# A change to a kernel

A Trainium2 kernel in Tile. Each change is traced through the code before it is run; then its result is given, and at the end why.

## The inputs

From the reference program:

~~~python
D_MODEL = 1024
BATCH = 1
SEQ = 512
DEPTH = 2
CHUNK = 64
Q_BLOCK = 128
MEM_LEN = 256
N_MIXERS = 2
ROPE_THETA = 500000.0
LN_EPS = 1e-5
DEEPNORM_ALPHA = (2.0 * DEPTH) ** 0.25
DEEPNORM_BETA = (8.0 * DEPTH) ** -0.25
DIFF_HEADS = 8
DIFF_HEAD_DIM = 64
DIFF_ROPE_DIM = DIFF_HEAD_DIM // 4
MLA_HEADS = 8
MLA_Q_RANK = 256
MLA_KV_RANK = 256
MLA_ROPE_DIM = 32
MLA_NOPE_DIM = 96
MLA_V_DIM = 128
IDX_HEADS = 16
IDX_DIM = 64
IDX_ROPE_DIM = IDX_DIM // 4
IDX_TOPK_MAX = 256
MEM_HEADS = 4
MEM_HEAD_DIM = D_MODEL // MEM_HEADS
N_GROUPS = 4
EXPERTS_PER_GROUP = 4
N_EXPERTS = N_GROUPS * EXPERTS_PER_GROUP
EXPERT_TOP_K = 2
EXPERT_FF = 512
N_DIFF_LAYERS = (DEPTH + 1) // 2
N_DSA_LAYERS = DEPTH // 2
kernel_name = "hybrid_diff_dsa_hmoe_deepnorm_encoder"
~~~

The reference program's inputs, by name, type and shape:

~~~text
x: float32 [1, 512, 1024]
mem: float32 [1, 256, 1024]
positions: int32 [1, 512]
a_w_in: float32 [1, 1024, 3072]
a_lambda: float32 [1, 4, 64]
a_subln_g: float32 [1, 128]
a_w_out: float32 [1, 1024, 1024]
b_w_in: float32 [1, 1024, 624]
b_q_norm_g: float32 [1, 256]
b_kv_norm_g: float32 [1, 256]
b_w_uq: float32 [1, 256, 1024]
b_w_qidx: float32 [1, 256, 1024]
b_w_uk: float32 [1, 8, 256, 96]
b_w_uv: float32 [1, 8, 256, 128]
b_w_out: float32 [1, 1024, 1024]
mem_w_kv: float32 [1024, 2048]
xa_w_q: float32 [2, 1024, 1024]
xa_w_out: float32 [2, 1024, 1024]
moe_w_group: float32 [2, 1024, 4]
moe_b_group: float32 [2, 4]
moe_w_expert: float32 [2, 1024, 16]
moe_b_expert: float32 [2, 16]
moe_w_gate: float32 [2, 16, 1024, 512]
moe_w_up: float32 [2, 16, 1024, 512]
moe_w_down: float32 [2, 16, 512, 1024]
ln_g: float32 [2, 3, 1024]
ln_b: float32 [2, 3, 1024]
~~~

## The kernel

This version passes the check below. Parts that the changes do not touch are left out, as marked.

~~~python
import math
import re
from contextlib import ExitStack
import numpy as np
import concourse.bass as bass
import concourse.tile as tile
from concourse import mybir
from concourse._compat import with_exitstack
from concourse.masks import make_identity
F32 = mybir.dt.float32
F32R = mybir.dt.float32r
F16 = mybir.dt.float16
BF16 = mybir.dt.bfloat16
I32 = mybir.dt.int32
AF = mybir.ActivationFunctionType
ALU = mybir.AluOpType
AX = mybir.AxisListType
ENG = mybir.EngineType
P = 128
D = 1024
S = 512
NT = S // P
MEM = 256
NE = 16
CHUNK = 64
EPS = 1e-5
ALPHA = (2.0 * 2) ** 0.25
NEG = -1.0e30
TOPK = 128
CAP = 128
NONE = 600
BIG = 4096.0
NX = 6
S0 = 2
DBL = (5, 11)
HP = 400
FILL = [["q2"], ["v1", "q3"], ["q4"], ["v2", "q5"], ["m0", "q6"], ["v3", "q7"], ["m1", "m2"], ["m3"]]
NFIRST = 3
RING = 7
EX = 8
XN = 57
DSA0 = ("P0", "P1", "F0 P2", "F1 P3")
DSA = ("F2 q0 F3 q1 s0 s1 q2 s2 q3 s3 u0 u1 u2 u3 "
       "k0 k1 k2 k3 k4 k5 k6 k7 v0 v1 v2 v3 x1 a0 x2 a1 x3 a2 a3")
LNS = 768
TG = 2
TLNS = 1024
TMAN = {mybir.EngineType.DVE}
SCT = 4
WB = 6
RB = 3
TWO_PI = 2.0 * math.pi
# ... lines 53 to 55 left out
RMAGIC = 1.5 * 2.0 ** 23
PI_IN = 3.1415925
IF_ENG = [ENG.PE, ENG.DVE, ENG.Activation, ENG.Pool, ENG.SP]
@with_exitstack
def encoder(ctx: ExitStack, tc: tile.TileContext, I, out):
    nc = tc.nc
    const = ctx.enter_context(tc.tile_pool(name="const", bufs=1))
    sb = ctx.enter_context(tc.tile_pool(name="sb", bufs=2))
    ps = ctx.enter_context(tc.tile_pool(name="ps", bufs=2, space=bass.MemoryType.PSUM))
    dr = ctx.enter_context(tc.tile_pool(name="dr", bufs=1, space=bass.MemoryType.DRAM))
    def mm(name):
        return ps.tile([P, 512], F32, tag="mm", name=name, bufs=2)
    def tp(name):
        return ps.tile([P, 512], F32, tag="tp", name=name, bufs=2)
    def sc2(name):
        return ps.tile([P, 1024], F32, tag="sc", name=name, bufs=2)
    BUFS = dict(a=3, b=2, c=2, d=2, e=2, f=2, g=2)
    def t4(tag, name, shape=None, dtype=F32):
        return sb.tile(shape or [P, 1024], dtype, tag=tag, name=name, bufs=BUFS[tag])
    def t2(tag, name, shape=None, dtype=F32):
        return sb.tile(shape or [P, 512], dtype, tag=tag, name=name, bufs=BUFS[tag])
    def act8(name, shape, dtype=F32R):
        return sb.tile(shape, dtype, tag="act", name=name, bufs=8)
    def w8(name, shape, dtype=F32R):
        return sb.tile(shape, dtype, tag="W", name=name, bufs=WB)
    def r8(name, shape):
        return sb.tile(shape, F32, tag="R", name=name, bufs=RB)
    class Tall:
        def __init__(self, name, dtype=F32R):
            self.t = [act8(f"{name}{q}", [P, 4, S], dtype) for q in range(2)]
        def __call__(self, k, c=slice(0, S)):
            return self.t[k // 4][:, k % 4, c]
    def small(name, shape, dtype=F32, bufs=2):
        return sb.tile(shape, dtype, tag="_" + re.sub(r"\d+", "", name), name=name, bufs=bufs)
    ctx.enter_context(tc.manual_schedule(engines={ENG.SP, ENG.Pool}))
    ident = const.tile([P, P], F32, name="ident")
    make_identity(nc, ident)
    junk = const.tile([P, 1024], BF16, name="junk")
    iota = sb.tile([P, P], F32, tag="e", name="iotaw", bufs=BUFS["e"])
    nc.gpsimd.iota(iota, pattern=[[1, P]], base=0, channel_multiplier=0, allow_small_or_imprecise_dtypes=True)
    iota16 = const.tile([P, P], F16, name="iota16")
    nc.vector.tensor_copy(iota16, iota)
    pidx = const.tile([P, 1], F32, name="pidx")
    nc.gpsimd.iota(pidx, pattern=[[0, 1]], base=0, channel_multiplier=1, allow_small_or_imprecise_dtypes=True)
    tokm = const.tile([P, NT], F16, name="tokm")
    tokf = const.tile([P, NT], F32, name="tokf")
# ... lines 102 to 104 left out
    tokp = const.tile([P, NT, 3], F32, name="tokp")
# ... lines 106 to 109 left out
    iotab = const.tile([P, P], F32, name="iotab")
    nc.vector.tensor_scalar(iotab, iota, BIG, None, op0=ALU.add)
    tri = const.tile([P, P], BF16, name="tri")
    nc.vector.tensor_scalar(tri, iota, pidx, None, op0=ALU.is_gt)
    iota_w = iota
    iota = const.tile([P, NE], F32, name="iota")
    nc.vector.tensor_copy(iota, iota_w[:, 0:NE])
    ones_b = const.tile([P, P], BF16, name="ones_b")
    nc.vector.memset(ones_b, 1.0)
    mrow = const.tile([1, P], BF16, name="mrow")
    nc.vector.memset(mrow[:, 0:CHUNK], NEG)
    nc.vector.memset(mrow[:, CHUNK:P], 0.0)
    mcol = const.tile([1, P], BF16, name="mcol")
    nc.vector.memset(mcol[:, 0:CHUNK], 0.0)
    nc.vector.memset(mcol[:, CHUNK:P], 1.0)
    posi = const.tile([P, NT], I32, name="posi")
    nc.gpsimd.dma_start(posi, I["positions"].rearrange("o (t p) -> p (o t)", p=P))
    CS = const.tile([P, NT, 32], F32, name="CS")
    SN = const.tile([P, NT, 32], F32, name="SN")
    CSD = const.tile([P, NT, 16], F32, name="CSD")
    SND = const.tile([P, NT, 16], F32, name="SND")
    def rope_tables():
        fr = const.tile([P, 16], F32, name="fr")
# ... lines 133 to 135 left out
        posf = const.tile([P, NT], F32, name="posf")
# ... lines 137 to 157 left out
    def rsqrt(x, n, name, mul, add):
# ... lines 159 to 173 left out
        return y
    def wsplit(raw, hi, lo, scale=None, chunks=1):
        if scale is None:
            n = raw.shape[1] // chunks
            for c in (slice(j * n, j * n + n) for j in range(chunks)):
                nc.scalar.activation(hi[:, c], raw[:, c], AF.Copy)
                nc.vector.tensor_tensor(lo[:, c], raw[:, c], hi[:, c].bitcast(F32), op=ALU.subtract)
        else:
            for k in range(raw.shape[1]):
                nc.scalar.activation(hi[:, k], raw[:, k], AF.Copy, scale=scale(k))
                nc.vector.scalar_tensor_tensor(lo[:, k], raw[:, k], scale(k), hi[:, k].bitcast(F32),
                                               op0=ALU.mult, op1=ALU.subtract)
        return hi, lo
    class Stream:
        def __init__(self):
            self.units, self.raw, self.n = [], {}, 0
        def add(self, name, src, shape=(P, 8, 256), scale=None, alloc=w8, depth=RB):
            loads = src if callable(src) else (lambda raw: [(raw, src)])
            self.units.append((name, loads, list(shape), scale, alloc, depth))
        def ahead(self, depth, q=nc.sync):
            for m in range(self.n, min(self.n + depth, len(self.units))):
                if m not in self.raw:
                    nm, loads, shape, _, alloc, _ = self.units[m]
                    self.raw[m] = r8(f"{nm}r", shape)
                    for sl, src in loads(self.raw[m]):
                        q.dma_start(sl, src)
        def get(self, name, chunks=1):
            n = self.n
            nm, _, shape, scale, alloc, depth = self.units[n]
            assert nm == name, (nm, name)
            self.ahead(1)
            W = wsplit(self.raw[n], alloc(name + "h", shape), alloc(name + "l", shape), scale, chunks)
            self.n += 1
            self.ahead(depth)
            return W
    U = Stream()
    def ts(t):
        return slice(t * P, (t + 1) * P)
    def mm3(o, terms):
        n = len(terms)
        for i, (lh, ll, rh, rl) in enumerate(terms):
            nc.tensor.matmul(o, lh, rh, start=i == 0, stop=False)
            nc.tensor.matmul(o, lh, rl, start=False, stop=False)
            nc.tensor.matmul(o, ll, rh, start=False, stop=i == n - 1)
    def split_evac(hi, lo, src):
        nc.scalar.activation(hi, src, AF.Copy)
        nc.vector.tensor_sub(lo, src, hi.bitcast(F32))
    def to_T(src, hT, t, name, halves=False):
        if halves:
            pts = [mm(f"{name}{q}") for q in range(2)]
# ... lines 224 to 237 left out
    def rope(dst, src, cs, sn, n, half, name):
        c = cs.unsqueeze(1).to_broadcast([P, n, 2 * half])
        t1 = small("rpa", [P, n, 2 * half], bufs=1)
        t2 = small("rpb", [P, n, 2 * half], bufs=1)
        nc.vector.tensor_tensor(t1, src, c, op=ALU.mult)
        nc.vector.tensor_tensor(t2[:, :, 0:half], src[:, :, half:],
                                sn[:, 0:half].unsqueeze(1).to_broadcast([P, n, half]), op=ALU.mult)
        nc.vector.tensor_tensor(t2[:, :, half:], src[:, :, 0:half],
                                sn[:, half:].unsqueeze(1).to_broadcast([P, n, half]), op=ALU.mult)
        nc.vector.tensor_tensor(dst, t1, t2, op=ALU.add)
    def load_gb(i, j, q=nc.gpsimd):
        g = t4("a", f"g{i}{j}")
        q.dma_start(g, I["ln_g"][i, j].partition_broadcast(P))
        b = t4("a", f"b{i}{j}")
        q.dma_start(b, I["ln_b"][i, j].partition_broadcast(P))
        return g, b
    def ln_stats(hx, sums, name, eps=EPS):
        nmu = small(name + "m", [P, 1])
        if len(sums) == 2:
            nc.vector.tensor_scalar(nmu, sums[0], sums[1], -1.0 / D, op0=ALU.add, op1=ALU.mult)
        else:
            nc.vector.tensor_scalar(nmu, sums[0], -1.0 / D, None, op0=ALU.mult)
        ss = small(name + "s", [P, 1])
        nc.scalar.activation(junk, hx, AF.Square, bias=nmu, accum_out=ss)
        return nmu, rsqrt(ss, 1, name, 1.0 / D, eps)
    def ln_scale(hx, nmu, gb):
        nc.vector.scalar_tensor_tensor(hx, hx, nmu, gb[0], op0=ALU.add, op1=ALU.mult)
    last_shift = [None]
    def ln_shift(hx, rstd, gb, n=LNS):
        c = slice(0, n)
        last = nc.vector.scalar_tensor_tensor(hx[:, c], hx[:, c], rstd, gb[1][:, c], op0=ALU.mult, op1=ALU.add)
        if n < D:
            c = slice(n, D)
            nc.gpsimd.tensor_scalar(hx[:, c], hx[:, c], rstd, None, op0=ALU.mult)
            nc.gpsimd.tensor_tensor(hx[:, c], hx[:, c], gb[1][:, c], op=ALU.add)
        last_shift[0] = last
    def out_proj(oT, src, ij, name, after, R=None, pre=None):
# ... lines 275 to 277 left out
        for hf in range(2):
            W = [U.get(f"{name}w{hf}{q}") for q in range(2)]
# ... lines 280 to 299 left out
    def reload(src, name, tags="abcd", q=nc.gpsimd, t0=0):
        hx = []
        for t, tag in enumerate(tags, t0):
            x = t4(tag, f"{name}{t}")
            q.dma_start(x, src[ts(t), :])
            hx.append(x)
        return hx
    def diff_attention(x_ap):
        w_in = I["a_w_in"][0]
        hT = (Tall("xTh"), Tall("xTl"))
# ... lines 310 to 325 left out
        nlam = const.tile([P, 1], F32, name="nlam")
# ... lines 327 to 333 left out
        def qk_proj(h):
            W = U.get(f"wqk{h}") if h else W0
# ... lines 336 to 368 left out
        def v_proj(g):
            W = U.get(f"wv{g}")
            vs[g] = t4("b", f"V{g}", [P, NT, 256])
            for th in range(2):
                pv = mm(f"pv{g}{th}")
                for u in range(2):
                    c = ts(2 * th + u)
                    mm3(pv[:, u * 256:(u + 1) * 256],
                        [(hT[0](k, c), hT[1](k, c), W[0][:, k, :], W[1][:, k, :]) for k in range(8)])
                nc.any.tensor_copy(vs[g][:, 2 * th:2 * th + 2, :], pv.rearrange("p (u n) -> p u n", u=2))
        def attend(h):
            V = vs[h // 2][:, :, ts(h % 2)]
            Q, K = qkT[h][:, 0], qkT[h][:, 1]
# ... lines 382 to 434 left out
    mk_d = dr.tile([4, P, 2, MEM], F32, name="mk_d")
    mv_d = dr.tile([4, P, 2, MEM], F32, name="mv_d")
    memT = []
    def mem_T():
        mh = w8("memTh", [P, 8, MEM])
        ml = w8("memTl", [P, 8, MEM])
        for u in range(2):
            mt = t4("d", f"mem{u}")
            nc.sync.dma_start(mt, I["mem"][0, u * P:(u + 1) * P, :])
            pt = sc2(f"mT{u}")
            for k in range(8):
                nc.tensor.transpose(pt[:, k * P:(k + 1) * P], mt[:, k * P:(k + 1) * P], ident)
            v = pt.rearrange("p (k n) -> p k n", k=8)
            split_evac(mh[:, :, ts(u)], ml[:, :, ts(u)], v)
        memT.extend([mh, ml])
    def mem_kv(h):
# ... lines 451 to 453 left out
        W = U.get(f"mwk{h}")
# ... lines 455 to 462 left out
        W = U.get(f"mwv{h}")
# ... lines 464 to 471 left out
    def mem_attention(i, hT):
        oT = (Tall(f"xoTh{i}"), Tall(f"xoTl{i}"))
        Qs = {}
        def q_proj(h):
            nm = f"{i}{h}"
            W = U.get(f"xwq{nm}")
            Q = Qs[h] = t4("a", f"xQ{nm}", [P, 2, S])
            o = [mm(f"xq{nm}{dt}") for dt in range(2)]
            for hf in range(2):
                c = slice(hf * 256, hf * 256 + 256)
                for dt in range(2):
                    mm3(o[dt][:, c], [(W[0][:, k, ts(dt)], W[1][:, k, ts(dt)], hT[0](k, c), hT[1](k, c))
                                      for k in range(8)])
            for dt in range(2):
                nc.any.tensor_copy(Q[:, dt, :], o[dt])
        def attend(h):
            nm = f"{i}{h}"
            Q = Qs[h]
# ... lines 490 to 528 left out
    h_d = dr.tile([S, D], F32, name="h_d")
    acc_d = dr.tile([S, D], F32, name="acc_d")
# ... lines 531 to 554 left out
        pt = tp(f"hTf{nm}")
# ... lines 556 to 569 left out
    def router_logits(R, t, stats):
        lg, rc = R["lg"][:, t, :], R["c"]
        nc.vector.scalar_tensor_tensor(lg, rc[:, 0:20], stats[0], lg, op0=ALU.mult, op1=ALU.add)
        nc.vector.tensor_tensor(lg, lg, R["lp"][:, 0:20], op=ALU.add)
        nc.vector.scalar_tensor_tensor(lg, lg, stats[1], rc[:, 20:40], op0=ALU.mult, op1=ALU.add)
    def router(i, R):
        lg = R["lg"]
        V = nc.vector
        n_ = [0]
        def T(shape, dtype=F32):
            n_[0] += 1
            if shape[1:] == [NT, NE] and dtype == F32:
                return sb.tile(shape, dtype, tag="rt", name=f"rt{i}_{n_[0]}", bufs=12)
            return sb.tile(shape, dtype, tag=f"rt{n_[0]}", name=f"rt{i}_{n_[0]}", bufs=1)
        def bc(x, n):
            return x.unsqueeze(2).to_broadcast([P, NT, n])
        def first(val, mx, n):
            m = T([P, NT, n])
            V.tensor_tensor(m, val, bc(mx, n), op=ALU.is_lt)
            V.scalar_tensor_tensor(m, m, 1000.0, iota[:, 0:n].unsqueeze(1).to_broadcast([P, NT, n]),
                                   op0=ALU.mult, op1=ALU.add)
            ix = T([P, NT])
            V.tensor_reduce(ix, m, axis=AX.X, op=ALU.min)
            oh = T([P, NT, n])
            V.tensor_tensor(oh, iota[:, 0:n].unsqueeze(1).to_broadcast([P, NT, n]), bc(ix, n), op=ALU.is_equal)
            return ix, oh
# ... lines 596 to 600 left out
        _, gsel = first(g, gm, 4)
# ... lines 602 to 614 left out
        sel = T([P, NT, 16])
        V.tensor_tensor(sel, oh1, oh2, op=ALU.add)
# ... lines 617 to 627 left out
        V.scalar_tensor_tensor(posm, pre, BIG, sel, op0=ALU.add, op1=ALU.mult)
# ... lines 629 to 707 left out
        V.tensor_reduce(xs, xm, axis=AX.X, op=ALU.add)
        V.tensor_scalar(xs, xs, float(NE - 1), None, op0=ALU.min)
        ex = T([P, NE])
        V.tensor_tensor(ex, exc, srv, op=ALU.subtract)
# ... lines 712 to 720 left out
    def expert_units(i, e):
        def w(nm):
            a = I["moe_w_" + nm][i]
            return a[e] if isinstance(e, int) else a[bass.ds(e, 1)].rearrange("o a b -> (o a) b")
        us = []
        for nm in ("gate", "up"):
            for kh in range(2):
                us.append((w(nm)[kh * 512:(kh + 1) * 512, :].rearrange("(k p) f -> p k f", p=P), [P, 4, 512]))
        for q in range(2):
            us.append((w("down")[q * 256:(q + 1) * 256, :].rearrange("(k p) f -> p k f", p=P), [P, 2, 1024]))
        return us
    last_ix = [None]
    def slot_tokens(pos, nm):
        o = tp(f"pi{nm}")
        for t in range(NT):
            oh = sb.tile([P, P], F16, tag="oh", name=f"oh{nm}{t}", bufs=2)
            nc.vector.tensor_scalar(oh, iota16, pos[:, t:t + 1], None, op0=ALU.is_equal)
            nc.tensor.matmul(o[:, 0:1], oh, tokm[:, t:t + 1], start=t == 0, stop=t == NT - 1)
        idx = small(f"ix{nm}", [P, 1], I32)
        last_ix[0] = nc.vector.tensor_scalar(idx, o[:, 0:1], float(NONE), None, op0=ALU.add)
        return idx
    def slot_rows(who, cv, e, base, nm):
        pw = small(f"pw{nm}", [P, NT, 8], bufs=3)
        pv = small(f"pv{nm}", [P, NT, 8], bufs=2)
        pb = small(f"pb{nm}", [P, NT, 6], BF16, bufs=3)
        for k, o in enumerate((pw, pv)):
            nc.vector.scalar_tensor_tensor(o, who[k].unsqueeze(2).to_broadcast([P, NT, 8]), e, cv[k],
                                           op0=ALU.is_equal, op1=ALU.mult)
# ... lines 749 to 751 left out
        for t in range(NT):
            oh.append(sb.tile([P, P], BF16, tag="ohf", name=f"oh{nm}{t}", bufs=4))
# ... lines 754 to 757 left out
        return pw, pb, oh
    def slot_sums(rows, nm):
        o = tp(f"pi{nm}")
        for t in range(NT):
            nc.tensor.matmul(o[:, 0:6], rows[2][t], rows[1][:, t, :], start=t == 0, stop=t == NT - 1)
        return o
    def slot_out(rows, o, nm):
        sw = small(f"sw{nm}", [P, 2], bufs=8)
        nc.vector.tensor_reduce(sw, o[:, 0:6].rearrange("p (a b) -> p a b", a=2), axis=AX.X, op=ALU.add)
        idx = small(f"sx{nm}", [P, 1], I32, bufs=8)
        nc.vector.tensor_scalar(idx, sw[:, 1:2], float(NONE), None, op0=ALU.add)
        return idx, sw[:, 0:1], rows[0]
    def slots(who, cv, e, base, nm):
        rows = slot_rows(who, cv, e, base, nm)
        return slot_out(rows, slot_sums(rows, nm), nm)
    def gather_begin(nm):
        x = t4("a", f"xg{nm}")
        nc.gpsimd.memset(x, 0.0)
        return x
    def gather(idx, x):
        nc.gpsimd.indirect_dma_start(out=x, out_offset=None, in_=h_d[:, :],
                                     in_offset=bass.IndirectOffsetOnAxis(ap=idx[:, 0:1], axis=0),
                                     bounds_check=S - 1, oob_is_err=False)
    def turn_mm(x, nm):
        pt = sc2(f"xgT{nm}")
        for k in range(8):
            nc.tensor.transpose(pt[:, ts(k)], x[:, ts(k)], ident)
        return pt.rearrange("p (k n) -> p k n", k=8)
    def turn_out(pt, nm, both=None):
        if both is None:
            both = (t4("b", f"xh{nm}", [P, 8, P], F32R), t4("c", f"xl{nm}", [P, 8, P], F32R))
        split_evac(both[0], both[1], pt)
        return both
    def ff_in(o, kh, xT, W):
        for k in range(4):
            a = 4 * kh + k
            for j, (l, r) in enumerate(((0, 0), (0, 1), (1, 0))):
                nc.tensor.matmul(o, xT[l][:, a, :], W[r][:, k, :], start=a == j == 0, stop=a == 7 and j == 2)
    def hid_T(hid, nm):
        pt = tp(f"hT{nm}")
        for f in range(4):
            nc.tensor.transpose(pt[:, ts(f)], hid[:, ts(f)], ident)
        return pt
    def hid_split(pt, nm, tag="e"):
        hs = [t2(tag, f"hs{v}{nm}", [P, 512], F32R) for v in "hl"]
        split_evac(hs[0], hs[1], pt)
        return hs
    def put_back(py, ix, sw, nm):
        y = t4("d", f"y{nm}")
        nc.scalar.activation(y, py, AF.Copy, scale=sw)
        nc.gpsimd.indirect_dma_start(out=acc_d[:, :], out_offset=bass.IndirectOffsetOnAxis(ap=ix[:, 0:1], axis=0),
                                     in_=y, in_offset=None, bounds_check=S - 1, oob_is_err=False,
                                     compute_op=ALU.add)
    def down_part(q, py, hs, Dq, halves=(0, 1)):
        for f in range(2):
            for n in halves:
                c = slice(n * 512, (n + 1) * 512)
                for k, (a, b) in enumerate(((0, 0), (0, 1), (1, 0))):
                    nc.tensor.matmul(py[:, c], hs[a][:, ts(2 * q + f)], Dq[b][:, f, c], start=q == f == k == 0,
                                     stop=q == f == 1 and k == 2)
    def moe_order():
        order = []
        for p in range(NE):
            down = [(p - 1, 4), (p - 1, 5)] if p else []
            into = [(p, j) for j in range(4)]
            order += into + down if p + 1 < NE else into[:2] + down + into[2:] + [(p, 4), (p, 5)]
        return order
    ORDER = moe_order()
    def ring_slot(n):
        return n if n < XN else n + 1
    PERM, XU = {}, {}
    def moe(i, R, before, after, first):
        rt = router(i, R)
        xg, xT = {}, {}
        blocks = {p: ([p, NE + DBL.index(p)] if p in DBL else [p]) for p in range(NE)}
        for v in range(2):
            xg[v] = gather_begin(f"{i}_{v}")
        posm = next(rt)
        SX = {}
        def rows(v):
            p = v if v < NE else DBL[v - NE]
            return slot_rows(who, cv, prm[:, p:p + 1], None if v < NE else float(CAP), f"{i}_{v}")
        def block(j):
            nm = f"{i}_x{j}"
            ix, sw, _ = slots(who, cv, xtra["e"][:, j:j + 1], xtra["b"][:, j:j + 1], nm)
            nc.gpsimd.memset(XG, 0.0)
            gather(ix, XG)
            turn_out(turn_mm(XG, nm), nm, XT)
            ev = nc.values_load(xtra["ei"][0:1, j:j + 1], engines=[ENG.SP], min_val=0, max_val=NE - 1)
            us = expert_units(i, ev)
            def W(q):
                src, shape = us[q]
                hi, lo, raw = [t.rearrange("p (a b) -> p a b", a=shape[1]) for t in X + [XR]]
                nc.sync.dma_start(raw, src)
                nc.scalar.activation(hi, raw, AF.Copy)
                nc.vector.tensor_tensor(lo, raw, hi.bitcast(F32), op=ALU.subtract)
                return hi, lo
            pg, pu = mm(f"pg{nm}"), mm(f"pu{nm}")
            hid = t2("f", f"hid{nm}")
            for kh in range(2):
                ff_in(pg, kh, XT, W(kh))
            nc.scalar.activation(hid, pg, AF.Silu)
            for kh in range(2):
                ff_in(pu, kh, XT, W(2 + kh))
            nc.vector.tensor_tensor(hid, hid, pu, op=ALU.mult)
            hs = hid_split(hid_T(hid, nm), nm, "g")
            py = sc2(f"py{nm}")
            for q in range(2):
                down_part(q, py, hs, W(4 + q))
            put_back(py, ix, sw, nm)
        def extra(j):
            with tc.If(nx > j):
                block(j)
                if j + 1 < NX:
                    extra(j + 1)
        def last_select():
            sel = t2("g", f"bsel{i}", [P, S], F32R)
            ix = small(f"lx{i}", [P, 1])
            nc.vector.tensor_copy(ix, SX[NE - 1][0])
            for t in range(NT):
                nc.vector.tensor_scalar(sel[:, ts(t)], iota16, float(t * P), ix, op0=ALU.add, op1=ALU.is_equal)
            return sel, SX[NE - 1][2]
        unit = dict(enumerate(first))
        made = [len(first)]
        used = [0]
        def refill(slot):
            while made[0] < len(ORDER) and ring_slot(made[0]) <= slot + RING:
                n = made[0]
                if n == XN and not X:
                    X.extend((act8, w8)[n % 7 % 2](f"X{i}{k}", [P, 2048]) for k in range(2))
                    if slot + RING == n:
                        return
                p, j = ORDER[n]
                unit[n] = U.get(f"mw{i}_{p}_{j}")
                made[0] += 1
        def take(p, j):
            n = used[0]
            assert ORDER[n] == (p, j), (ORDER[n], p, j)
            used[0] += 1
            return unit.pop(n), ring_slot(n)
        X = []
        pg, pu, hid, pt, hs, py, R_ = {}, {}, {}, {}, {}, {}, {}
        def name(v):
            return f"{i}_{v}"
        def way_in(o, cur, p, j):
            W, n = take(p, j)
            for v in cur:
                if j % 2 == 0:
                    o[v] = mm(f"p{'gu'[j // 2]}{name(v)}")
                ff_in(o[v], j % 2, xT[v], W)
            return n
        def way_down(p):
            for q in range(2):
                W, n = take(p, 4 + q)
                for v in blocks[p]:
                    if q == 0:
                        py[v] = sc2(f"py{name(v)}")
                    down_part(q, py[v], hs[v], W)
                if q:
                    for v in blocks[p]:
                        put_back(py.pop(v), *SX[v][:2], name(v))
                yield n
        def turn(v):
            pt = turn_mm(xg.pop(v), name(v))
            return lambda: xT.__setitem__(v, turn_out(pt, name(v)))
        with tc.manual_schedule(engines={ENG.PE, ENG.Activation, ENG.DVE}):
            for v in range(S0):
                gather(slot_tokens(posm[:, :, v], name(v)), xg[v])
                if v == 0:
                    refill(3 - RING)
            turn(0)()
            prm, PERM[i] = next(rt)
            refill(4 - RING)
            who, cv = next(rt)
            refill(6 - RING)
            for p in range(NE):
                cur, nxt = blocks[p], blocks.get(p + 1, [])
                new = blocks.get(p + 2, []) + (list(range(S0)) if p == 0 else [])
                for v in new:
                    if v >= S0:
                        xg[v] = gather_begin(name(v))
                refill(way_in(pg, cur, p, 0))
                n = way_in(pg, cur, p, 1)
                for v in cur:
                    hid[v] = t2("f", f"hid{name(v)}")
                    nc.scalar.activation(hid[v], pg.pop(v), AF.Silu)
                refill(n)
                for v in new:
                    R_[v] = rows(v)
                    if len(new) > 1:
                        SX[v] = slot_out(R_[v], slot_sums(R_[v], name(v)), name(v))
                if p + 1 == NE:
                    for n in way_down(p - 1):
                        refill(n)
                refill(way_in(pu, cur, p, 2))
                n = way_in(pu, cur, p, 3)
                for v in new:
                    if v not in SX:
                        pt[v] = slot_sums(R_[v], name(v))
                for v in cur:
                    nc.vector.tensor_tensor(hid[v], hid[v], pu.pop(v), op=ALU.mult)
                    xT.pop(v)
                for v in new:
                    if v not in SX:
                        SX[v] = slot_out(R_[v], pt.pop(v), name(v))
                    if v >= S0:
                        gather(SX[v][0], xg[v])
                for v in nxt[:1]:
                    done = turn(v)
                    refill(n)
                    done()
                if not nxt:
                    refill(n)
                if p == 2:
                    xtra = next(rt)
                if 0 < p < NE - 1:
                    down = way_down(p - 1)
                    refill(next(down))
                    n = next(down)
                for v in nxt[1:]:
                    turn(v)()
                pts = [hid_T(hid[v], name(v)) for v in cur]
                for k, v in enumerate(cur):
                    hs[v] = hid_split(pts[k], name(v), "eg"[k])
                if 0 < p < NE - 1:
                    refill(n)
                if p == 4:
                    nx = nc.values_load(xtra["n"][0:1, 0:1], engines=IF_ENG, min_val=0, max_val=NX)
                if p + 3 == NE:
                    sel, wsel = last_select()
                if p == EX:
                    XG = gather_begin(f"{i}_x")
                    XT = (t4("b", f"Xh{i}", [P, 8, P], F32R), t4("c", f"Xl{i}", [P, 8, P], F32R))
                    XR = r8(f"XR{i}", [P, 2048])
                    extra(0)
        nm = name(NE - 1)
        hT = hs[NE - 1]
        W = [take(NE - 1, 4 + q)[0] for q in range(2)]
        hx = reload(acc_d, f"mhx{i}", "aaab")
        gb = (t4("c", f"mg{i}"), t4("b", f"mb{i}"))
        nc.sync.dma_start(gb[0], I["ln_g"][i, 2].partition_broadcast(P))
        if i == 0:
            U.ahead(RB)
        nc.sync.dma_start(gb[1], I["ln_b"][i, 2].partition_broadcast(P))
        py = sc2(f"py{nm}")
        yh, yl = (t4("d", f"by{v}{i}", [P, D], F32R) for v in "hl")
        down_part(0, py, hT, W[0])
        for n in range(2):
            c = slice(n * 512, (n + 1) * 512)
            down_part(1, py, hT, W[1], (n,))
            with tc.high_priority(offset=HP):
                split_evac(yh[:, c], yl[:, c], py[:, c])
        before()
        sums, nmu, ss = (small(f"m{v}{i}", [P, NT]) for v in "snq")
        def add(t):
            pc = sc2(f"pc{nm}{t}")
            for n in range(2):
                c = slice(n * 512, (n + 1) * 512)
                nc.tensor.matmul(pc[:, c], sel[:, ts(t)], yh[:, c], start=True, stop=False)
                nc.tensor.matmul(pc[:, c], sel[:, ts(t)], yl[:, c], start=False, stop=True)
            nc.vector.scalar_tensor_tensor(hx[t], pc, wsel[:, t, 1:2], hx[t], op0=ALU.mult, op1=ALU.add,
                                           accum_out=sums[:, t:t + 1])
            nc.vector.tensor_scalar(nmu[:, t:t + 1], sums[:, t:t + 1], -1.0 / D, None, op0=ALU.mult)
            nc.scalar.activation(junk, hx[t], AF.Square, bias=nmu[:, t:t + 1], accum_out=ss[:, t:t + 1])
# ... lines 1022 to 1035 left out
    def dsa(hT, W3):
# ... lines 1037 to 1041 left out
        widx = const.tile([P, NT, 16], F32, name="widx")
        pbs = {}
        def compress_mm(t):
            c = ts(t)
            pb = pbs[t] = sc2(f"bp{t}")
            p1, p2 = pb[:, 0:512], pb[:, 512:624]
            for j, W in enumerate(W3[0:2]):
                mm3(p1[:, j * 256:(j + 1) * 256],
                    [(hT[0](k, c), hT[1](k, c), W[0][:, k, :], W[1][:, k, :]) for k in range(8)])
            mm3(p2, [(hT[0](k, c), hT[1](k, c), W3[2][0][:, k, :], W3[2][1][:, k, :]) for k in range(8)])
# ... lines 1052 to 1106 left out
        def qi(t):
            if "qi" not in W2:
                with tc.issue_after(last_shift[0].ins):
                    W2["qi"] = U.get("bwqi")
            qproj(W2["qi"], t, 16, 8, CSD, SND, qiT, "qi")
        def uq(t):
            if "uq" not in W2:
                W2["uq"] = U.get("bwuq")
            qproj(W2["uq"], t, 8, 16, CS, SN, qT, "uq")
# ... lines 1116 to 1144 left out
        def uk(h):
            if "uk" not in W2:
                W2["uk"] = U.get("bwuk")
            Wuk = W2["uk"]
            o = mm(f"bk{h}")
            nc.tensor.matmul(o, emb, krT, start=True, stop=False)
            for k in range(2):
                for a, b in ((0, 0), (0, 1), (1, 0)):
                    nc.tensor.matmul(o, Wuk[a][:, k, h, :], cT[b][:, 2 + k, :], start=False,
                                     stop=k == 1 and a == 1)
            nc.scalar.activation(kT(h), o, AF.Copy)
        V = []
# ... lines 1157 to 1171 left out
        def topk(t):
            m = masks[t]
            for r in range(TOPK // 8):
                m8 = small(f"m8{t}{r}", [P, 8], bufs=4)
                nc.vector.max(m8, m)
                nc.vector.match_replace(out=m, in_to_replace=m8, in_values=m, imm_value=3.0e8 * NEG)
            nc.vector.tensor_scalar(m, m, 3.0e8 * NEG, NEG, op0=ALU.not_equal, op1=ALU.mult)
# ... lines 1179 to 1222 left out
        def run(order):
            for st in order.split():
                steps[st[0]](int(st[1:]))
        return run, oT
    gsub = const.tile([P, 1], F32, name="gsub")
    gq = const.tile([P, 2], F32, name="gq")
    gkv = const.tile([P, 2], F32, name="gkv")
    def plan():
        def k256(ap, c):
            return ap[:, c:c + 256].rearrange("(k p) n -> p k n", p=P)
        def k2(ap):
            return ap.rearrange("(k p) n -> p k n", p=P)
        w_in = I["a_w_in"][0]
        def qk(h):
            def loads(raw):
                return [(raw[:, :, ts(j)],
                         w_in[:, j * D + h * P:j * D + (h + 1) * P].rearrange("(k p) n -> p k n", p=P))
                        for j in range(2)]
            U.add(f"wqk{h}", loads)
        def v(g):
            U.add(f"wv{g}", k256(w_in, 2 * D + g * 256))
        def m(h):
            U.add(f"mwk{h}", k256(I["mem_w_kv"], h * 256))
            U.add(f"mwv{h}", k256(I["mem_w_kv"], D + h * 256))
        for f in ["q0", "v0", "q1"] + sum(FILL, []):
            dict(q=qk, v=v, m=m)[f[0]](int(f[1]))
        def proj(name, ap, scale=None):
            for hf in range(2):
                for q in range(2):
                    U.add(f"{name}w{hf}{q}", k256(ap, hf * 512 + q * 256), scale=scale)
        def bq(k):
            return gq[:, k:k + 1]
        def bkv(k):
            return gkv[:, k:k + 1]
        def heads(ap, w):
            def loads(raw):
                if w < P:
                    nc.gpsimd.memset(raw[:, :, :, 0:P - w], 0.0)
                return [(raw[:, k, :, P - w:], ap[:, ts(k), :].rearrange("h p n -> p h n")) for k in range(2)]
            return loads
        for i in range(2):
            if i == 0:
                proj("op0", I["a_w_out"][0], lambda k: gsub)
            else:
# ... lines 1267 to 1269 left out
                U.add("bwr", w_b[:, 512:624].rearrange("(k p) n -> p k n", p=P), (P, 8, 112),
                      alloc=lambda name, shape: t4("d", name, shape, F32R))
                U.add("bwqi", k2(I["b_w_qidx"][0]), (P, 2, D), bq)
                U.add("bwuq", k2(I["b_w_uq"][0]), (P, 2, D), bq)
# ... lines 1274 to 1279 left out
            for n, (p, j) in enumerate(ORDER):
                def loads(raw, i=i, p=p, j=j):
                    if (i, p) not in XU:
                        e = p
                        if p >= S0:
                            e = nc.values_load(PERM[i][0:1, p:p + 1], engines=[ENG.SP], min_val=0, max_val=NE - 1)
                        XU[i, p] = expert_units(i, e)
                    return [(raw, XU[i, p][j][0])]
                free = ORDER.index((S0, 0)) if n < RING else len(ORDER)
                U.add(f"mw{i}_{p}_{j}", loads, (P, 4, 512) if j < 4 else (P, 2, 1024),
                      alloc=(act8, w8)[ring_slot(n) % 7 % 2], depth=min(RB - (XN <= n < XN + 2), free - n - 1))
    plan()
    nc.gpsimd.dma_start(gsub, I["a_subln_g"].rearrange("o d -> d o"))
    nc.gpsimd.dma_start(gq, I["b_q_norm_g"].rearrange("o (k p) -> p (o k)", p=P))
    nc.gpsimd.dma_start(gkv, I["b_kv_norm_g"].rearrange("o (k p) -> p (o k)", p=P))
    x_ap = I["x"][0]
    h2_d = dr.tile([S, D], F32, name="h2_d")
    oT = diff_attention(x_ap)
    nl = 2
    for i in range(nl):
        hT = (Tall(f"hTh{i}"), Tall(f"hTl{i}"))
        def after0(t, h):
            nc.gpsimd.dma_start(h_d[ts(t), :], h)
            to_T(h, hT, t, f"hT{i}{t}")
        out_proj(oT, h2_d if i else x_ap, (i, 0), f"op{i}", after0)
        oT = mem_attention(i, hT)
        R = router_begin(i)
        def after1(t, h):
            nc.gpsimd.dma_start(h_d[ts(t), :], h)
            nc.sync.dma_start(acc_d[ts(t), :], h)
        first = []
        def pre(t):
            if t < NFIRST:
                first.append(U.get(f"mw{i}_{ORDER[t][0]}_{ORDER[t][1]}"))
        out_proj(oT, h_d, (i, 1), f"xp{i}", after1, R, pre)
        gT, W3, D3 = [], [], []
        def before():
            if i + 1 < nl:
                gT.extend([Tall("gTh"), Tall("gTl")])
                W3.extend(U.get(n, SCT) for n in ("bwq", "bwkv"))
                D3.extend(dsa(gT, W3))
        def after2(t, h):
            if i + 1 == nl:
                nc.sync.dma_start(out[0, ts(t), :], h)
            else:
                nc.sync.dma_start(h2_d[ts(t), :], h)
                to_T(h, gT, t, f"gT{i}{t}", True)
                if t == 0:
                    W3.append(U.get("bwr", SCT))
                D3[0](DSA0[t])
# ... lines 1330 to 1333 left out
_INS = ["x", "mem", "positions", "a_w_in", "a_lambda", "a_subln_g", "a_w_out",
# ... lines 1335 to 1338 left out
_OUTS = [((1, 512, 1024), "float32")]
def kernel(**inputs):
# ... lines 1341 to 1344 left out
    for name in _INS:
        a = np.ascontiguousarray(inputs[name])
        arrays[f"in_{name}_dram"] = a
        aps[name] = nc.dram_tensor(f"in_{name}_dram", a.shape, mybir.dt.from_np(a.dtype), kind="ExternalInput").ap()
    outs = [nc.dram_tensor(f"out_{i}_dram", shape, mybir.dt.from_np(np.dtype(d)), kind="ExternalOutput").ap()
# ... lines 1350 to 1355 left out
~~~

## The check

Each version is built for the chip and then run in the instruction-level simulator with its race detector on. The run must end, and the outputs must be finite and agree with the reference within bounds. A version can fail by a data race, a semaphore race, a deadlock, NaN or inf, wrong values, a read of memory that it has not written, or a refusal by the build. The simulator fills memory that was never written with NaN and refuses most reads of bytes that still belong to an earlier tile. Tile gives a tile its slot at its first write; tiles of one tag take their slots in the order in which the code first writes them, while other ready work may be reordered; a deadlock over slots is found when the kernel is built.

## Change 1, to the kernel above

~~~diff
--- before.py
+++ after.py
@@ -37,8 +37,6 @@
 FILL = [["q2"], ["v1", "q3"], ["q4"], ["v2", "q5"], ["m0", "q6"], ["v3", "q7"], ["m1", "m2"], ["m3"]]
 NFIRST = 3
 RING = 7
-EX = 8
-XN = 57
 DSA0 = ("P0", "P1", "F0 P2", "F1 P3")
 DSA = ("F2 q0 F3 q1 s0 s1 q2 s2 q3 s3 u0 u1 u2 u3 "
        "k0 k1 k2 k3 k4 k5 k6 k7 v0 v1 v2 v3 x1 a0 x2 a1 x3 a2 a3")
@@ -725,9 +723,9 @@
         us = []
         for nm in ("gate", "up"):
             for kh in range(2):
-                us.append((w(nm)[kh * 512:(kh + 1) * 512, :].rearrange("(k p) f -> p k f", p=P), [P, 4, 512]))
+                us.append((w(nm).rearrange("(p k) f -> p k f", p=P)[:, 4 * kh:4 * kh + 4, :], [P, 4, 512]))
         for q in range(2):
-            us.append((w("down")[q * 256:(q + 1) * 256, :].rearrange("(k p) f -> p k f", p=P), [P, 2, 1024]))
+            us.append((w("down").rearrange("(p k) f -> p k f", p=P)[:, 2 * q:2 * q + 2, :], [P, 2, 1024]))
         return us
     last_ix = [None]
     def slot_tokens(pos, nm):
@@ -781,7 +779,7 @@
     def turn_mm(x, nm):
         pt = sc2(f"xgT{nm}")
         for k in range(8):
-            nc.tensor.transpose(pt[:, ts(k)], x[:, ts(k)], ident)
+            nc.tensor.transpose(pt[:, ts(k)], x.rearrange("n (p k) -> n k p", k=8)[:, k, :], ident)
         return pt.rearrange("p (k n) -> p k n", k=8)
     def turn_out(pt, nm, both=None):
         if both is None:
@@ -796,7 +794,7 @@
     def hid_T(hid, nm):
         pt = tp(f"hT{nm}")
         for f in range(4):
-            nc.tensor.transpose(pt[:, ts(f)], hid[:, ts(f)], ident)
+            nc.tensor.transpose(pt[:, ts(f)], hid.rearrange("n (p k) -> n k p", k=4)[:, f, :], ident)
         return pt
     def hid_split(pt, nm, tag="e"):
         hs = [t2(tag, f"hs{v}{nm}", [P, 512], F32R) for v in "hl"]
@@ -823,8 +821,6 @@
             order += into + down if p + 1 < NE else into[:2] + down + into[2:] + [(p, 4), (p, 5)]
         return order
     ORDER = moe_order()
-    def ring_slot(n):
-        return n if n < XN else n + 1
     PERM, XU = {}, {}
     def moe(i, R, before, after, first):
         rt = router(i, R)
@@ -880,22 +876,16 @@
         unit = dict(enumerate(first))
         made = [len(first)]
         used = [0]
-        def refill(slot):
-            while made[0] < len(ORDER) and ring_slot(made[0]) <= slot + RING:
-                n = made[0]
-                if n == XN and not X:
-                    X.extend((act8, w8)[n % 7 % 2](f"X{i}{k}", [P, 2048]) for k in range(2))
-                    if slot + RING == n:
-                        return
-                p, j = ORDER[n]
-                unit[n] = U.get(f"mw{i}_{p}_{j}")
+        def refill(n):
+            while made[0] < min(len(ORDER), n + RING + 1):
+                p, j = ORDER[made[0]]
+                unit[made[0]] = U.get(f"mw{i}_{p}_{j}")
                 made[0] += 1
         def take(p, j):
             n = used[0]
             assert ORDER[n] == (p, j), (ORDER[n], p, j)
             used[0] += 1
-            return unit.pop(n), ring_slot(n)
-        X = []
+            return unit.pop(n), n
         pg, pu, hid, pt, hs, py, R_ = {}, {}, {}, {}, {}, {}, {}
         def name(v):
             return f"{i}_{v}"
@@ -925,86 +915,87 @@
                 gather(slot_tokens(posm[:, :, v], name(v)), xg[v])
                 if v == 0:
                     refill(3 - RING)
+            refill(5 - RING)
             turn(0)()
             prm, PERM[i] = next(rt)
-            refill(4 - RING)
             who, cv = next(rt)
             refill(6 - RING)
+            late = None
             for p in range(NE):
                 cur, nxt = blocks[p], blocks.get(p + 1, [])
-                new = blocks.get(p + 2, []) + (list(range(S0)) if p == 0 else [])
+                new = blocks.get(p + 2, [])
                 for v in new:
-                    if v >= S0:
-                        xg[v] = gather_begin(name(v))
+                    xg[v] = gather_begin(name(v))
+                    R_[v] = rows(v)
+                    if len(new) > 1:
+                        SX[v] = slot_out(R_[v], slot_sums(R_[v], name(v)), name(v))
+                        gather(SX[v][0], xg[v])
+                if late is not None:
+                    refill(late)
                 refill(way_in(pg, cur, p, 0))
                 n = way_in(pg, cur, p, 1)
                 for v in cur:
                     hid[v] = t2("f", f"hid{name(v)}")
                     nc.scalar.activation(hid[v], pg.pop(v), AF.Silu)
                 refill(n)
-                for v in new:
-                    R_[v] = rows(v)
-                    if len(new) > 1:
-                        SX[v] = slot_out(R_[v], slot_sums(R_[v], name(v)), name(v))
                 if p + 1 == NE:
                     for n in way_down(p - 1):
                         refill(n)
                 refill(way_in(pu, cur, p, 2))
                 n = way_in(pu, cur, p, 3)
-                for v in new:
-                    if v not in SX:
-                        pt[v] = slot_sums(R_[v], name(v))
+                if len(new) == 1:
+                    pt = slot_sums(R_[new[0]], name(new[0]))
                 for v in cur:
                     nc.vector.tensor_tensor(hid[v], hid[v], pu.pop(v), op=ALU.mult)
                     xT.pop(v)
-                for v in new:
-                    if v not in SX:
-                        SX[v] = slot_out(R_[v], pt.pop(v), name(v))
-                    if v >= S0:
-                        gather(SX[v][0], xg[v])
+                if len(new) == 1:
+                    v = new[0]
+                    SX[v] = slot_out(R_[v], pt, name(v))
+                    gather(SX[v][0], xg[v])
                 for v in nxt[:1]:
                     done = turn(v)
                     refill(n)
                     done()
-                if not nxt:
-                    refill(n)
+                if p == 0:
+                    for v in range(S0):
+                        R_[v] = rows(v)
+                        SX[v] = slot_out(R_[v], slot_sums(R_[v], name(v)), name(v))
                 if p == 2:
                     xtra = next(rt)
                 if 0 < p < NE - 1:
                     down = way_down(p - 1)
                     refill(next(down))
-                    n = next(down)
+                    late = next(down)
                 for v in nxt[1:]:
                     turn(v)()
                 pts = [hid_T(hid[v], name(v)) for v in cur]
                 for k, v in enumerate(cur):
                     hs[v] = hid_split(pts[k], name(v), "eg"[k])
-                if 0 < p < NE - 1:
-                    refill(n)
+                if p + 3 == NE:
+                    sel, wsel = last_select()
                 if p == 4:
                     nx = nc.values_load(xtra["n"][0:1, 0:1], engines=IF_ENG, min_val=0, max_val=NX)
-                if p + 3 == NE:
-                    sel, wsel = last_select()
-                if p == EX:
-                    XG = gather_begin(f"{i}_x")
-                    XT = (t4("b", f"Xh{i}", [P, 8, P], F32R), t4("c", f"Xl{i}", [P, 8, P], F32R))
-                    XR = r8(f"XR{i}", [P, 2048])
-                    extra(0)
+            W = [take(NE - 1, 4 + q)[0] for q in range(2)]
+            hT = hs[NE - 1]
+            py = sc2(f"py{i}_{NE - 1}")
+            down_part(0, py, hT, W[0])
+            for n in range(2):
+                down_part(1, py, hT, W[1], (n,))
+            X = [w8(f"X{i}{k}", [P, 2048]) for k in range(2)]
+            XR = act8(f"XR{i}", [P, 2048], F32)
+            XG = gather_begin(f"{i}_x")
+            XT = (t4("b", f"Xh{i}", [P, 8, P], F32R), t4("c", f"Xl{i}", [P, 8, P], F32R))
+            extra(0)
         nm = name(NE - 1)
-        hT = hs[NE - 1]
-        W = [take(NE - 1, 4 + q)[0] for q in range(2)]
         hx = reload(acc_d, f"mhx{i}", "aaab")
         gb = (t4("c", f"mg{i}"), t4("b", f"mb{i}"))
         nc.sync.dma_start(gb[0], I["ln_g"][i, 2].partition_broadcast(P))
         if i == 0:
             U.ahead(RB)
         nc.sync.dma_start(gb[1], I["ln_b"][i, 2].partition_broadcast(P))
-        py = sc2(f"py{nm}")
         yh, yl = (t4("d", f"by{v}{i}", [P, D], F32R) for v in "hl")
-        down_part(0, py, hT, W[0])
         for n in range(2):
             c = slice(n * 512, (n + 1) * 512)
-            down_part(1, py, hT, W[1], (n,))
             with tc.high_priority(offset=HP):
                 split_evac(yh[:, c], yl[:, c], py[:, c])
         before()
@@ -1287,7 +1278,7 @@
                     return [(raw, XU[i, p][j][0])]
                 free = ORDER.index((S0, 0)) if n < RING else len(ORDER)
                 U.add(f"mw{i}_{p}_{j}", loads, (P, 4, 512) if j < 4 else (P, 2, 1024),
-                      alloc=(act8, w8)[ring_slot(n) % 7 % 2], depth=min(RB - (XN <= n < XN + 2), free - n - 1))
+                      alloc=(act8, w8)[n % 7 % 2], depth=min(RB, free - n - 1))
     plan()
     nc.gpsimd.dma_start(gsub, I["a_subln_g"].rearrange("o d -> d o"))
     nc.gpsimd.dma_start(gq, I["b_q_norm_g"].rearrange("o (k p) -> p (o k)", p=P))
~~~

### Trace

1. The hunks, in order.
 - Constants: `EX` and `XN` go.
 - `expert_units`: gate, up and down rows are taken as `(p k)` instead of `(k p)`. Tile shapes stay [P,4,512] and [P,2,1024].
 - `turn_mm` and `hid_T`: the transposes read columns with step 8 and step 4. PSUM tags are sc and tp.
 - `ring_slot` goes. `refill` and `take` count plain unit numbers. Tags act and W.
 - The expert loop: `refill(5 - RING)` comes before the first turn, `late` carries a refill into the next p, rows and gathers move, and `pt` becomes one tile. Tags a, tp and the small tags.
 - The extras move from p == 8 to after the loop. X comes from W, XR from act, XG from a, XT from b and c. The last `down_part` calls move ahead of them, so py (sc) is held across them.
 - `plan`: alloc uses `n % 7 % 2`, and depth loses the XN term.

2. Do the new weight layout and transposes agree? Gate row d = 8p + a sits at partition p, slot a, and half kh takes a = 4kh..4kh+3. `turn_mm` puts columns 8p + k into block k, so partition p of block k holds feature 8p + k. `ff_in` pairs `xT[l][:, a, :]` with `W[r][:, k, :]` at a = 4*kh + k, so both name row 8p + a. For down, row 4p + k with k = 2q + f meets `hs[a][:, ts(2 * q + f)]`, whose partition p holds hidden column 4p + 2q + f. The sum over rows is only permuted. `block` takes the same helpers, so the layouts agree there too.

3. Is the strided transpose operand legal? `x.rearrange(...)[:, k, :]` keeps dim 0 as the partitions and has one element step of 8 (fp32, 32 bytes) along the row. The Trainium skill, on SBUF, says that partitions come from dim 0 and that later dims step inside the row; this keeps to it. The PSUM output stays contiguous. Closed.

4. Does the ring hold without the gap? Units per p: 4 at p = 0, 6 for p = 1..14, 8 at p = 15; 4 + 84 + 8 = 96. For n % 7 = 0..6 the allocator is act, W, act, W, act, W, act. Seven units in a row use 4 × 2 = 8 act tiles and 3 × 2 = 6 W tiles, which equals bufs 8 and WB 6. `refill(n)` makes up to unit n + 7 after unit n is used, so unit n + 7 takes the place of n. Closed by `min(len(ORDER), n + RING + 1)`.

5. Does an early load need PERM before it exists? `refill(5 - RING)` makes units up to 5. ORDER begins with p0 j0..3 (0..3), p1 j0..3 (4..7), p0 down (8, 9), p2 (10). At n = 5, depth is min(3, 10 - 5 - 1) = 3, so units 6, 7, 8 are loaded, all of p below 2. `refill(6 - RING)` comes after `prm, PERM[i] = next(rt)`. Closed.

6. Does `late` leave a unit unmade? At p = 1, `late` is the second down unit, number 9, refilled at the start of p = 2, which makes up to 16. In the middle, p = 8 does the same one trip later. At p = 15, `refill(late)` with unit 87 (the last of p = 14) makes up to 94, and using 88 makes 95. Every `take` finds its unit.

7. Tag a with doubles: at p = 3, new = [5, 16] and xg[4] is still waiting for its turn; three tiles, bufs 3. At p = 4, live are 5, 16 and 6; three again. `SX` for 0 and 1 is written at p = 0, before `way_down(0)` at p = 1. The `pt` tile is consumed by `slot_out` in the same trip, and `turn` has its own local `pt`. Closed.

8. X and XR at the end: the last W units are 89, 92 and 94; the two X tiles follow 89 = (15, 1), which has been used. XR follows the hi tile of act unit 90 = (14, 4), also used. XG (a), XT (b, c) come after all xg and xT of the loop are consumed. `gb` and `hx` come later in the code. No block there.

9. py across the extras: sc has two bufs. py of block 15 is read only by the `split_evac` after the extras, so one slot stays held. `block` then needs one sc tile for `turn_mm`, consumed by `turn_out`, and afterwards one for its own py, consumed by `put_back`. With slots taken from a free pool, one remaining slot serves them in turn. Nothing is certain here.

10. Which other tiles are now alive across the extras? `last_select` runs at p + 3 == NE, that is p = 13, and makes `sel = t2("g", f"bsel{i}", [P, S], F32R)`, written there by four `tensor_scalar`s. Its last readers are the matmuls `nc.tensor.matmul(pc[:, c], sel[:, ts(t)], ...)` in `add`, after the extras. So sel holds one g slot from p = 13 on. `BUFS` gives g = 2.

11. Does `block` use g? `hs = hid_split(hid_T(hid, nm), nm, "g")`, and `hid_split` makes `[t2(tag, ...) for v in "hl"]`: two g tiles, both live until `down_part(q, py, hs, W(4 + q))`, since each reads `hs[0]` and `hs[1]`. In the old order the extras ran at p = 8, with sel five trips in the future, so two g tiles fitted. The other g users in the expert loop are the second blocks of p = 5 and 11 (`"eg"[k]`), whose tiles are released after `way_down` at p = 6 and 12, so sel itself gets a slot.

12. By hand at `block(0)` for i = 0: sel holds slot one, the hi tile of hs takes slot two at its first write, and the lo tile needs a third. Slot two is freed only by the block's down matmuls, which need lo. Slot one is freed only by `add`, which stands after the If in manual order on PE, Activation and DVE, and reads py evacuated after it. The wait cannot be met. The If does not soften this: its instructions are laid out and given slots whatever nx is at run time. No hunk alters `BUFS` or the "g" in `block`.

13. The remaining places: hs[15] sits in tag e and is read before the extras; hid of the block sits in f, with hid[15] already read by `hid_T`. Lines left out in `router` cannot release sel earlier.

14. Weighing: the layout change and the ring are consistent, and the sc hold is survivable. The fault is that three g tiles must live at once in two slots, on every schedule, for i = 0 already. It would be met when the kernel is built, as a deadlock over slots.

Verdict before the run: it deadlocks (chance of passing: 4 in 100).

### Result

The version deadlocked.

~~~text
DeadlockException: Deadlock detected!
Tile xgT0_x0_8662 (needed by I-8633, BassTileConditionalBlock from kernel.py::865) is waiting for a slot of tag 'sc' of pool 'ps' (bufs=2); only 1 of that tag's slots is held (by py0_15_8601), but this control-flow block can't start until as many are free as its body uses.
If the tiles on a line above must be live at the same time, raise bufs= for their tag or give some of them another tag.
  line 1342, in kernel: with tile.TileContext(nc, schedule_with_timeline_sim=True) as tc:
~~~

## Trying a fix

The message says that xgT0_x0, first written in the conditional block, waits for tag sc: py0_15 holds one of two slots, and the block needs all the slots its body uses before it starts. The change moved the last `down_part` calls ahead of `extra(0)`, while `split_evac` stays behind it. The body makes a `turn_mm` tile and its own py, so it counts two sc slots; taking turns in one is not allowed, against step 9. Likewise sel, made at p = 13, holds one of two g slots while `block` needs both for hs. One repair is to free both tags at the If. Evacuating py early would instead fill both d slots, which `put_back` needs. Running the extras before the last down matmuls and making sel afterwards frees sc and g.

~~~diff
--- before.py
+++ after.py
@@ -972,8 +972,12 @@
                 for k, v in enumerate(cur):
                     hs[v] = hid_split(pts[k], name(v), "eg"[k])
-                if p + 3 == NE:
-                    sel, wsel = last_select()
                 if p == 4:
                     nx = nc.values_load(xtra["n"][0:1, 0:1], engines=IF_ENG, min_val=0, max_val=NX)
+            X = [w8(f"X{i}{k}", [P, 2048]) for k in range(2)]
+            XR = act8(f"XR{i}", [P, 2048], F32)
+            XG = gather_begin(f"{i}_x")
+            XT = (t4("b", f"Xh{i}", [P, 8, P], F32R), t4("c", f"Xl{i}", [P, 8, P], F32R))
+            extra(0)
+            sel, wsel = last_select()
             W = [take(NE - 1, 4 + q)[0] for q in range(2)]
             hT = hs[NE - 1]
@@ -982,9 +986,4 @@
             for n in range(2):
                 down_part(1, py, hT, W[1], (n,))
-            X = [w8(f"X{i}{k}", [P, 2048]) for k in range(2)]
-            XR = act8(f"XR{i}", [P, 2048], F32)
-            XG = gather_begin(f"{i}_x")
-            XT = (t4("b", f"Xh{i}", [P, 8, P], F32R), t4("c", f"Xl{i}", [P, 8, P], F32R))
-            extra(0)
         nm = name(NE - 1)
         hx = reload(acc_d, f"mhx{i}", "aaab")
~~~

At the If, sc and g are now empty. Held across it are hs[15] in e, which the body does not use, and units 94 and 95: two of six W tiles and two of eight act tiles, leaving room for both X tiles and XR. The small tags of sel's inputs differ from the block's. Risks are the longer lives of `nx` and the router's tiles, and left-out lines; the slot counts favour a pass. Chance of passing: 77 in 100.

The patched version passed the check.

The run confirms that freeing sc and g together is enough for the check; the patched version was not run on a chip. It cures the sc fault for the check. It gives up one part of the change: the last `down_part` calls and `last_select` no longer stand ahead of the extras, though the extras stay after the loop. No run tested the move of `last_select` alone, so the g fault is not proven by a run.

## Why change 1 failed

The rule that decides is in the message: a control-flow block starts only when as many slots of a tag are free as its body uses. A tile whose reader is kept behind the block cannot give its slot back first. Here `split_evac`, the reader of `py`, stands behind the block and writes `yh` and `yl` in tag d. The block's `y` has the same tag and comes first in the code, and tiles of one tag are first written in code order.

The kernel at the head was protected by its order. It ran `extra(0)` at `p == EX`, after `way_down(7)` had ended in `put_back`, and made block 15's `py` after the loop. Its sel came at p = 13, after the extras.

On a chip. The build stops while the instructions are being ordered, so no program exists and nothing reaches a chip.

The trace in hindsight. The outcome was foretold from the wrong tag: step 12 blamed g, while the message names sc.

Step 9 is false in "one remaining slot serves them in turn", and step 14 repeats it: "the sc hold is survivable". Both rested on a guess about slots in an If.

Step 12 is false in "the hi tile of hs takes slot two at its first write": the block never starts. Its "in manual order on PE, Activation and DVE" is not borne out by the printed code either: that `with` ends after `extra(0)`, and `add` is defined outside it. Its count holds, though: `sel` has one of two g slots, and `hs` needs two. By the message's rule that would stop the block as well. No run shows this second fault alone; the patched version lacks it, since `last_select` now follows the extras.

To carry over. When tiles written before a `tc.If` block are not used in it and their readers are kept behind it, count for each tag the slots those tiles hold and the slots the body uses: both must fit in bufs before the block starts, even if the body's tiles would take turns.
